# A change to a kernel

A Trainium2 kernel in Tile. Each change is traced through the code before it is run; then its result is given, and at the end why.

## The inputs

From the reference program:

~~~python
D_MODEL = 1024
BATCH = 1
SEQ = 512
DEPTH = 2
DEC_BATCH = 1
DEC_SEQ = 256
PAST_LEN = 128
D_FF = 2816
BLOCK = 128
SGU_WIDTH = 512
SGU_GROUPS = 4
SGU_GROUP_DIM = SGU_WIDTH // SGU_GROUPS
HEAD_DIM = 64
ATT_HEADS = 8
ATT_KV_HEADS = 2
ATT_REP = ATT_HEADS // ATT_KV_HEADS
WINDOW = 128
ROPE_THETA = 500000.0
ROPE_DIM = HEAD_DIM // 4
AB_IN = 2 * SGU_WIDTH + (ATT_HEADS + 2 * ATT_KV_HEADS) * HEAD_DIM
AB_OUT = SGU_WIDTH + ATT_HEADS * HEAD_DIM
NA_HEADS = 16
NA_WIDTH = NA_HEADS * HEAD_DIM
NA_KH = 8
NA_KW = 16
GRID_W = 64
EPS = 1e-6
NEG_INF = -1e30
kernel_name = "hybrid_bidir_encoder_gmlp_swa_natten_macaron"
_drawn_inputs = setup_inputs
def setup_inputs(seed: int = 0) -> dict:
    key = jax.random.key(seed)
    ks = jax.random.split(key, 40)
    d = {}
    d['x_prompt'] = jax.random.normal(ks[0], (BATCH, SEQ, D_MODEL), jnp.float32)
    d['x_sample'] = jax.random.normal(ks[1], (DEC_BATCH, DEC_SEQ, D_MODEL), jnp.float32)
    d['l0_ffn1_norm'] = _gain(ks[2], (D_MODEL,))
    d['l0_ffn1_w_gate'] = _w(ks[3], (D_MODEL, D_FF), D_MODEL)
    d['l0_ffn1_w_up'] = _w(ks[4], (D_MODEL, D_FF), D_MODEL)
    d['l0_ffn1_w_down'] = _w(ks[5], (D_FF, D_MODEL), D_FF)
    d['l0_mix_norm'] = _gain(ks[6], (D_MODEL,))
    d['l0_w_in'] = _w(ks[7], (D_MODEL, AB_IN), D_MODEL)
    d['l0_sgu_ln_g'] = _gain(ks[8], (SGU_WIDTH,))
    d['l0_sgu_ln_b'] = 0.02 * jax.random.normal(ks[9], (SGU_WIDTH,), jnp.float32)
    d['l0_sgu_w'] = _w(ks[10], (SGU_GROUPS, BLOCK, BLOCK), BLOCK)
    d['l0_sgu_b'] = _gain(ks[11], (SGU_GROUPS, BLOCK))
    d['l0_sink'] = 0.5 * jax.random.normal(ks[12], (ATT_HEADS,), jnp.float32)
    d['l0_w_out'] = _w(ks[13], (AB_OUT, D_MODEL), AB_OUT)
    d['l0_ffn2_norm'] = _gain(ks[14], (D_MODEL,))
    d['l0_ffn2_w_gate'] = _w(ks[15], (D_MODEL, D_FF), D_MODEL)
    d['l0_ffn2_w_up'] = _w(ks[16], (D_MODEL, D_FF), D_MODEL)
    d['l0_ffn2_w_down'] = _w(ks[17], (D_FF, D_MODEL), D_FF)
    d['l1_ffn1_norm'] = _gain(ks[18], (D_MODEL,))
    d['l1_ffn1_w_gate'] = _w(ks[19], (D_MODEL, D_FF), D_MODEL)
    d['l1_ffn1_w_up'] = _w(ks[20], (D_MODEL, D_FF), D_MODEL)
    d['l1_ffn1_w_down'] = _w(ks[21], (D_FF, D_MODEL), D_FF)
    d['l1_mix_norm'] = _gain(ks[22], (D_MODEL,))
    d['l1_w_qkv'] = _w(ks[23], (D_MODEL, 3 * NA_WIDTH), D_MODEL)
    d['l1_rpb'] = 0.5 * jax.random.normal(ks[24], (NA_HEADS, 2 * NA_KH - 1, 2 * NA_KW - 1), jnp.float32)
    d['l1_w_out'] = _w(ks[25], (NA_WIDTH, D_MODEL), NA_WIDTH)
    d['l1_ffn2_norm'] = _gain(ks[26], (D_MODEL,))
    d['l1_ffn2_w_gate'] = _w(ks[27], (D_MODEL, D_FF), D_MODEL)
    d['l1_ffn2_w_up'] = _w(ks[28], (D_MODEL, D_FF), D_MODEL)
    d['l1_ffn2_w_down'] = _w(ks[29], (D_FF, D_MODEL), D_FF)
    d['final_norm'] = _gain(ks[30], (D_MODEL,))
    return d
def setup_inputs(seed=0):
    import zlib
    import numpy as np
    out = dict(_drawn_inputs(seed))
    spreads = {}
    factors = {'l0_ffn1_norm': 5.576,
     'l0_mix_norm': 3.531,
     'l0_sgu_ln_g': 7.362,
     'l0_sgu_ln_b': 6.806,
     'l0_sgu_b': 6.824,
     'l0_sink': 64.0,
     'l0_ffn2_norm': 7.994,
     'l1_ffn1_norm': 8.0,
     'l1_mix_norm': 8.0,
     'l1_ffn2_norm': 31.277,
     'final_norm': 7.626,
     'l1_rpb': 4.489}
    for name, (base, spread) in spreads.items():
        noise = np.random.default_rng([zlib.crc32(name.encode()), seed]).standard_normal(out[name].shape)
        drawn = base * np.exp(spread * noise) if base else spread * noise
        out[name] = __import__('jax').numpy.asarray(drawn.astype(out[name].dtype))
    for name, factor in factors.items():
        out[name] = (out[name] * factor).astype(out[name].dtype)
    return out
~~~

## The kernel

This version passes the check below. Parts that the changes do not touch are left out, as marked.

~~~python
from contextlib import ExitStack
import numpy as np
import concourse.bass as bass
import concourse.tile as tile
from concourse import mybir
from concourse.masks import make_identity
F32 = mybir.dt.float32
F32R = mybir.dt.float32r
BF16 = mybir.dt.bfloat16
I32 = mybir.dt.int32
AF = mybir.ActivationFunctionType
ALU = mybir.AluOpType
P = 128
D = 1024
KD = D // P
FF = 2816
TA, TB = 512, 256
T = TA + TB
GROUPS = ((0, TA), (TA, T))
EPS = 1e-6
NEG = -1e30
BLOCKS = ((0, 3), (3, 6), (6, 10), (10, 14), (14, 18), (18, 22))
NORMS = ("l0_ffn1_norm", "l0_mix_norm", "l0_ffn2_norm", "l1_ffn1_norm", "l1_mix_norm", "l1_ffn2_norm", "final_norm")
PHASES = ("l0f1", "l0m", "l0f2", "l1f1", "l1m", "l1f2")
RPB_PAD = 24
RPB_W = 31 + 2 * RPB_PAD
GAP0 = 2.2
GAP1 = 2.0
QBUFS = 1
VBUFS = 9
NMASK = 8 * (24 + 32 + 24) + 4 * (40 + 40)
WSIZES = {"l0_w_in": D * 1792, "l0_w_out": D * D, "l1_w_qkv": D * 3072, "l1_w_out": D * D}
for _f in ("l0_ffn1", "l0_ffn2", "l1_ffn1", "l1_ffn2"):
    for _w in ("gate", "up", "down"):
        WSIZES[f"{_f}_w_{_w}"] = D * FF
class Trunk:
    def __init__(self, ctx, tc, aps, phases=PHASES):
# ... lines 38 to 41 left out
        self.t = 0.0
        self.chains = []
        pool = lambda name, bufs, **kw: ctx.enter_context(tc.tile_pool(name=name, bufs=bufs, **kw))
        self.cp = pool("const", 1)
# ... lines 46 to 48 left out
        self.wp = pool("w", 4)
        self.np_ = pool("norm", 1)
        self.mm = pool("mm", 4, space=bass.MemoryType.PSUM)
        self.aux = pool("aux", 4, space=bass.MemoryType.PSUM)
        self.dram = pool("spill", 1, space=bass.MemoryType.DRAM)
    def unit(self, name, k0, nk, c0, n):
        nc = self.nc
        i = len(self.units)
        self.units.append((name, k0, nk, c0, n))
        size = P * nk * n
        src = self.aps["w"][self.woff : self.woff + size].rearrange("(p f) -> p f", p=P)
        self.woff += size
        raw = self.rawp.tile([P, nk * n], F32, tag="raw", name=f"raw{i}")
        nc.sync.dma_start(raw, src)
        hi = self.wp.tile([P, nk * n], F32R, tag="whi", name=f"whi{i}")
        lo = self.wp.tile([P, nk * n], F32R, tag="wlo", name=f"wlo{i}")
        nc.scalar.copy(hi, raw)
        nc.gpsimd.tensor_tensor(out=lo, in0=raw, in1=hi.bitcast(F32), op=ALU.subtract)
        v = lambda t: t.rearrange("p (k n) -> p k n", k=nk)
        return v(hi), v(lo)
    def psum(self, pool=None, tag="mm", name=None):
        pool = pool or self.mm
        self.pi += 1
        return pool.tile([P, 512], F32, tag=tag, name=f"ps_{name or tag}{self.pi}")
    def mmul(self, out, lhsT, rhs, start, stop, **kw):
        n = 1
        for d in rhs.shape[1:]:
            n *= d
        passes = 4 if rhs.dtype == F32 else 1
        self.t += passes * max(n / 2400, 0.107)
        self.nc.tensor.matmul(out, lhsT=lhsT, rhs=rhs, start=start, stop=stop, **kw)
    def tpose(self, out, src):
        self.t += 0.113
        self.nc.tensor.transpose(out, src, self.ident)
    def spawn(self, gen, delay=0.0):
        c = [self.t + delay, gen, False]
        self.chains.append(c)
        return c
    def step(self, c):
        if not c[2]:
            try:
                c[0] = self.t + next(c[1])
            except StopIteration:
                c[2] = True
    def tick(self):
        for c in list(self.chains):
            if not c[2] and c[0] <= self.t:
                self.step(c)
        self.chains = [c for c in self.chains if not c[2]]
    def drain(self, c=None):
        todo = [c] if c else self.chains
        while any(not c[2] for c in todo):
            c = min((c for c in todo if not c[2]), key=lambda c: c[0])
            self.t = max(self.t, c[0])
            self.step(c)
        self.chains = [c for c in self.chains if not c[2]]
    def mm3(self, ps, st, mv, first, last):
        self.mmul(ps, st[0], mv[0], first, False)
        self.mmul(ps, st[0], mv[1], False, False)
        self.mmul(ps, st[1], mv[0], False, last)
        self.tick()
    def xn_cols(self, k, c0, c1):
        return self.xh[k][:, c0:c1], self.xl[k][:, c0:c1]
    def proj(self, w, j0, nk, src, g, pool=None, tag="mm", n0=0):
        ps = self.psum(pool, tag)
        self.proj_part(ps, w, j0, range(nk), src, g, n0, True, True)
        return ps
    def proj_part(self, ps, w, j0, js, src, g, n0, first, last):
        c0, c1 = GROUPS[g]
        js = list(js)
        for j in js:
            self.mm3(
                ps[:, : c1 - c0],
                (w[0][:, j, n0 : n0 + P], w[1][:, j, n0 : n0 + P]),
                (src[0][j0 + j][:, c0:c1], src[1][j0 + j][:, c0:c1]),
                first and j == js[0],
                last and j == js[-1],
            )
    def load_x(self):
        self.x = []
        for m in range(KD):
            t = self.xp.tile([P, T], F32, tag=f"x{m}", name=f"x{m}")
            self.nc.sync.dma_start(t, self.aps["x"][m])
            self.x.append(t)
    def norm_begin(self, nxt):
        self.acc = self.np_.tile([P, T], F32, tag="acc", name="acc")
        self.nxt = nxt
        if nxt[0] != "last":
            self.xh = [self.xnp.tile([P, T], F32R, tag=f"xh{k}", name=f"xh{k}") for k in range(KD)]
            self.xl = [self.xnp.tile([P, T], F32R, tag=f"xl{k}", name=f"xl{k}") for k in range(KD)]
    def norm_add(self, m, g):
        nc = self.nc
        c0, c1 = GROUPS[g]
        kind, ni = self.nxt
        x = self.x[m][:, c0:c1]
        if m == 0:
            nc.scalar.activation(self.acc[:, c0:c1], x, AF.Square)
        else:
            sq = self.np_.tile([P, TA], F32, tag="nt", name="sq", bufs=3)
            nc.scalar.activation(sq[:, : c1 - c0], x, AF.Square)
            nc.vector.tensor_tensor(out=self.acc[:, c0:c1], in0=self.acc[:, c0:c1], in1=sq[:, : c1 - c0], op=ALU.add)
        if kind in ("m0", "m1"):
            gain = self.gains[:, ni * KD + m : ni * KD + m + 1]
            hl = (self.xh[m][:, c0:c1], self.xl[m][:, c0:c1])
            for src, hi, lo in self.columns(x, *hl, g=g) if kind == "m1" else [(x, *hl)]:
                nc.scalar.activation(hi, src, AF.Copy, scale=gain)
                nc.vector.scalar_tensor_tensor(
                    out=lo, in0=src, scalar=gain, in1=hi.bitcast(F32), op0=ALU.mult, op1=ALU.subtract
                )
    def columns(self, src, *dst, g):
        src = src.rearrange("p (r c) -> p r c", c=64)
        dst = [t.rearrange("p (c r) -> p r c", c=64) for t in dst]
        if g:
            return [(src, *dst)]
        return [
            (src[:, :, 0:56], *(t[:, :, 8:64] for t in dst)),
            (src[:, :, 56:64], *(t[:, :, 0:8] for t in dst)),
        ]
    def norm_tok(self, acc, c0, c1):
        nc = self.nc
        nb = (c1 - c0) // P
        ps = self.psum(self.aux, "aux")
        for b in range(nb):
            self.mmul(ps[:, b : b + 1], acc[:, c0 + b * P : c0 + (b + 1) * P], self.ones[:, 0:1], True, True)
        sm = self.np_.tile([P, 3, 6], F32, tag="sm", name="sm", bufs=3)
        it = self.np_.tile([P, 6], I32, tag="smi", name="smi", bufs=2)
        y = sm[:, 1, :nb]
        self.rsqrt(y, ps[:, :nb], 1.0 / D, sm[:, 0, :nb], sm[:, 2, :nb], it[:, :nb])
        return y
    def norm_spread(self, y, nb):
        nc = self.nc
        diag = self.np_.tile([P, 4, P], F32, tag="nt", name="diag", bufs=3)
        for b in range(nb):
            nc.vector.tensor_scalar(
                out=diag[:, b, :], in0=self.ident, scalar1=y[:, b : b + 1], scalar2=None, op0=ALU.mult
            )
        rb = self.psum(self.aux, "aux")
        self.mmul(rb[:, : nb * P], self.ones, diag[:, :nb, :].rearrange("p b q -> p (b q)"), True, True)
        return rb
    def norm_r(self, cols):
        nc = self.nc
        yield 2.0
        acc = self.acc
        if cols:
            acc = self.np_.tile([P, T], F32, tag="accp", name="accp")
            for src, dst in self.columns(self.acc[:, 0:TA], acc[:, 0:TA], g=0):
                nc.vector.tensor_copy(dst, src)
            for src, dst in self.columns(self.acc[:, TA:T], acc[:, TA:T], g=1):
                nc.vector.tensor_copy(dst, src)
            yield 1.0
        self.ry = self.norm_tok(acc, 0, T)
        self.rt = self.np_.tile([P, T], F32, tag="rt", name="rt")
        yield 2.5
        rb = self.norm_spread(self.ry[:, 0:4], 4)
        nc.scalar.copy(self.rt[:, 0:TA], rb)
        rb = self.norm_spread(self.ry[:, 4:6], 2)
        nc.scalar.copy(self.rt[:, TA:T], rb[:, 0:TB])
    def rsqrt(self, y, src, scale, v, h, it):
        nc = self.nc
        nc.vector.tensor_scalar(out=v, in0=src, scalar1=scale, scalar2=EPS, op0=ALU.mult, op1=ALU.add)
        nc.vector.tensor_scalar(
            out=it, in0=v.bitcast(I32), scalar1=1, scalar2=None, op0=ALU.logical_shift_right
        )
        nc.vector.tensor_scalar(
            out=y.bitcast(I32), in0=it, scalar1=-1, scalar2=0x5F3759DF, op0=ALU.mult, op1=ALU.add
        )
        for _ in range(3):
# ... lines 216 to 218 left out
    def norm_apply(self, g, ni):
        nc = self.nc
        c0, c1 = GROUPS[g]
        rb = self.norm_spread(self.norm_tok(self.acc, c0, c1), (c1 - c0) // P)
        for k in range(KD):
            t = self.np_.tile([P, TA], F32, tag="nt", name="xt", bufs=3)[:, : c1 - c0]
            nc.vector.scalar_tensor_tensor(
                out=t, in0=self.x[k][:, c0:c1], scalar=self.gains[:, ni * KD + k : ni * KD + k + 1],
                in1=rb[:, : c1 - c0], op0=ALU.mult, op1=ALU.mult,
            )
            self.split(self.xh[k][:, c0:c1], self.xl[k][:, c0:c1], t)
    def split(self, hi, lo, src, lo_eng=None):
        nc = self.nc
        nc.scalar.copy(hi, src)
        (lo_eng or nc.vector).tensor_tensor(out=lo, in0=src, in1=hi.bitcast(F32), op=ALU.subtract)
    def ffn(self, pre, ni):
# ... lines 235 to 237 left out
        hp = self.ctx2.enter_context(tc.tile_pool(name=f"h_{pre}", bufs=6, reuse_waits="tile"))
        hh, hl = {}, {}
        def gate_up(f):
            wg = self.unit(pre + "_w_gate", 0, KD, f * P, P)
            wu = self.unit(pre + "_w_up", 0, KD, f * P, P)
            hh[f] = hp.tile([P, T], F32R, tag="hh", name=f"hh{f}")
            hl[f] = hp.tile([P, T], F32R, tag="hl", name=f"hl{f}")
            for g in (0, 1):
                c0, c1 = GROUPS[g]
                pg = self.proj(wg, 0, KD, (self.xh, self.xl), g)
                pu = self.proj(wu, 0, KD, (self.xh, self.xl), g)
                s = hp.tile([P, TA], F32, tag="s", name="s", bufs=2)[:, : c1 - c0]
                ht = hp.tile([P, TA], F32, tag="ht", name="ht", bufs=2)[:, : c1 - c0]
# ... lines 251 to 264 left out
        def one(m, w, g):
            c0, c1 = GROUPS[g]
            ps = self.proj(w, k0, nk, (sh, sl), g, self.aux, "aux", (m % per) * P)
            x = self.x[m][:, c0:c1]
            nc.vector.scalar_tensor_tensor(
                out=x, in0=ps[:, : c1 - c0], scalar=scale, in1=x, op0=ALU.mult, op1=ALU.add
            )
            if last:
                self.norm_add(m, g)
# ... lines 274 to 286 left out
    def spill_x(self):
        self.xd = []
        for m in range(KD):
            d = self.dram.tile([P, T], F32, tag=f"xd{len(self.units)}_{m}", name=f"xd{len(self.units)}_{m}")
            self.nc.sync.dma_start(d, self.x[m])
            self.xd.append(d)
    def mixer_out(self, name, ot, early, chain, cols=False):
        nc = self.nc
        oh = [self.xnp.tile([P, T], F32R, tag=f"xh{k}", name=f"oh{k}") for k in range(KD)]
        ol = [self.xnp.tile([P, T], F32R, tag=f"xl{k}", name=f"ol{k}") for k in range(KD)]
        self.x = [None] * KD
        def ready(k):
            for c0, c1 in GROUPS:
                self.split(oh[k][:, c0:c1], ol[k][:, c0:c1], ot[k][:, c0:c1])
            self.x[k] = self.xp.tile([P, T], F32, tag=f"x{k}", name=f"x{k}")
            nc.sync.dma_start(self.x[k], self.xd[k])
        late = [k for k in range(KD) if k not in early]
        src = (oh, ol)
        ws = [self.unit(name, 0, KD, m * P, P) for m in (0, 1)]
        for k in early:
            ready(k)
        pend = {}
        for m in (0, 1):
            for g in (0, 1):
                pend[m, g] = self.psum()
                self.proj_part(pend[m, g], ws[m], 0, early, src, g, 0, True, False)
        self.drain(chain)
        for k in late:
            ready(k)
        self.norm_begin(self.following)
        def put(m, g, ps):
            c0, c1 = GROUPS[g]
            xv, pv = self.x[m][:, c0:c1], ps[:, : c1 - c0]
            if cols:
                xv = xv.rearrange("p (r c) -> p r c", c=64)
                pv = pv.rearrange("p (c r) -> p r c", c=64)
            nc.vector.scalar_tensor_tensor(out=xv, in0=pv, scalar=1.0, in1=xv, op0=ALU.mult, op1=ALU.add)
            self.norm_add(m, g)
        for (m, g), ps in pend.items():
            self.proj_part(ps, ws[m], 0, late, src, g, 0, False, True)
            put(m, g, ps)
        later = []
        for m in range(2, KD):
            w = self.unit(name, 0, KD, m * P, P)
            put(m, 0, self.proj(w, 0, KD, src, 0))
            if m >= 4:
                later.append((m, w))
            else:
                put(m, 1, self.proj(w, 0, KD, src, 1))
        for m, w in later:
            put(m, 1, self.proj(w, 0, KD, src, 1))
    def otile(self, k):
        return self.xp.tile([P, T], F32, tag=f"x{k}", name=f"o{k}")
    def finish_rows(self, pool, n, ps_list, outs, adds, init, sink=None):
        nc = self.nc
        st = pool.tile([P, 4, 8], F32, tag="st", name="st", bufs=3)
        mx, nm, sm, ri = (st[:, i, :] for i in range(4))
        for i in range(n):
            nc.vector.tensor_tensor_reduce(
                out=outs[i], in0=ps_list[i], in1=adds[i], scale=1.0, scalar=init[i],
                op0=ALU.add, op1=ALU.max, accum_out=mx[:, i : i + 1],
            )
        nc.vector.tensor_scalar(out=nm[:, :n], in0=mx[:, :n], scalar1=-1.0, scalar2=None, op0=ALU.mult)
        for i in range(n):
            nc.scalar.activation(
                outs[i], outs[i], AF.Exp, bias=nm[:, i : i + 1], accum_out=sm[:, i : i + 1]
            )
        if sink is not None:
            nc.vector.tensor_tensor(out=ri[:, :n], in0=sink, in1=nm[:, :n], op=ALU.add)
            nc.scalar.activation(ri[:, :n], ri[:, :n], AF.Exp)
            nc.vector.tensor_tensor(out=sm[:, :n], in0=sm[:, :n], in1=ri[:, :n], op=ALU.add)
        nc.vector.reciprocal(ri[:, :n], sm[:, :n])
        for i in range(n):
            nc.vector.tensor_scalar(
                out=outs[i], in0=outs[i], scalar1=ri[:, i : i + 1], scalar2=None, op0=ALU.mult
            )
    def mixer0(self):
        nc, tc = self.nc, self.tc
        self.spill_x()
        self.spawn(self.norm_r(False))
        mp = self.ctx2.enter_context(tc.tile_pool(name="m0", bufs=1, reuse_waits="tile"))
        xs = (self.xh, self.xl)
        tmp = lambda name: mp.tile([P, TA], F32, tag="tmp", name=name, bufs=3)
        rct = mp.tile([P, T], F32, tag="rct", name="rct")
        rst = mp.tile([P, T], F32, tag="rst", name="rst")
        for t, i in ((rct, 0), (rst, 1)):
            for c0, c1 in GROUPS:
                nc.sync.dma_start(t[:, c0:c1], self.aps["rope"][i, :, : c1 - c0])
        msk = mp.tile([P, 3 * P], F32, tag="msk", name="msk")
        nc.gpsimd.dma_start(msk, self.aps["gmask"])
        sink = mp.tile([P, 8], F32, tag="sink", name="sink")
        nc.gpsimd.dma_start(sink, self.aps["sink"].partition_broadcast(P))
        lng = mp.tile([P, 512], F32, tag="lng", name="lng")
        nc.gpsimd.dma_start(lng, self.aps["ln_g"].partition_broadcast(P))
        lnb = mp.tile([P, 512], F32, tag="lnb", name="lnb")
        nc.gpsimd.dma_start(lnb, self.aps["ln_b"].partition_broadcast(P))
        sb = mp.tile([P, 512], F32, tag="sb", name="sb")
# ... lines 384 to 386 left out
        swh = mp.tile([P, 4, P], F32R, tag="swh", name="swh")
        swl = mp.tile([P, 4, P], F32R, tag="swl", name="swl")
        self.split(swh.rearrange("p g j -> p (g j)"), swl.rearrange("p g j -> p (g j)"), swr)
        swap = [i ^ 8 if i < 16 else i for i in range(32)]
        def rope_tables():
            for t in (rct, rst):
                nc.vector.tensor_tensor(out=t, in0=t, in1=self.rt, op=ALU.mult)
        def roped(ps, c0, c1):
            n = c1 - c0
            t, u = tmp("rt")[:, :n], tmp("ru")[:, :n]
            nc.vector.stream_shuffle(out=u, in_=ps[:, :n], mask=swap)
            nc.vector.tensor_tensor(out=t, in0=ps[:, :n], in1=rct[:, c0:c1], op=ALU.mult)
            nc.vector.tensor_tensor(out=u, in0=u, in1=rst[:, c0:c1], op=ALU.mult)
            nc.vector.tensor_tensor(out=t, in0=t, in1=u, op=ALU.add)
            return t
        kh = [mp.tile([P, T], F32R, tag=f"kh{g}", name=f"kh{g}") for g in (0, 1)]
        kl = [mp.tile([P, T], F32R, tag=f"kl{g}", name=f"kl{g}") for g in (0, 1)]
        vt = mp.tile([P, 6, 2, P], F32R, tag="vt", name="vt")
        wk = self.unit("l0_w_in", 0, KD, 1536, P)
        wv = self.unit("l0_w_in", 0, KD, 1664, P)
        def v_tokens(vf, b0, nb):
            yield 1.5
            ps = self.psum(self.aux, "aux")
            for b in range(nb):
                self.tpose(ps[:, b * P : (b + 1) * P], vf[:, b * P : (b + 1) * P])
            pv = ps[:, : nb * P].rearrange("p (b g d) -> p b g d", b=nb, g=2)
            hi, lo = vt[:, b0 : b0 + nb, :, 0:64], vt[:, b0 : b0 + nb, :, 64:128]
            nc.scalar.copy(hi, pv)
            nc.vector.tensor_tensor(out=lo, in0=pv, in1=hi.bitcast(F32), op=ALU.subtract)
        pkv = [(self.proj(wk, 0, KD, xs, g), self.proj(wv, 0, KD, xs, g)) for g in (0, 1)]
        rope_tables()
        for g in (0, 1):
            c0, c1 = GROUPS[g]
            t = roped(pkv[g][0], c0, c1)
            for h in (0, 1):
                self.dup_split(kh[h], kl[h], t, h, c0, c1)
            vf = tmp("vf")
            nc.vector.tensor_tensor(
                out=vf[:, : c1 - c0], in0=pkv[g][1][:, : c1 - c0], in1=self.rt[:, c0:c1], op=ALU.mult
            )
            self.spawn(v_tokens(vf, c0 // P, (c1 - c0) // P))
        ot = [self.otile(k) for k in range(KD)]
        def q_heads(kv):
            qs = [mp.tile([P, T], F32R, tag=f"q{i}", name=f"q{i}", bufs=QBUFS) for i in range(4)]
            for m in range(2):
                w = self.unit("l0_w_in", 0, KD, 1024 + (2 * kv + m) * P, P)
                for g in (0, 1):
                    c0, c1 = GROUPS[g]
                    t = roped(self.proj(w, 0, KD, xs, g), c0, c1)
                    for h in (0, 1):
                        self.q_split(qs[2 * m + h], t, h, c0, c1)
            return qs
        def score(kv, qs, n):
            lo_b, hi_b = (0, 4) if n < 4 else (4, 6)
            blks = list(range(max(n - 1, lo_b), min(n + 2, hi_b)))
            nk = len(blks)
            cols = slice(blks[0] * P, (blks[-1] + 1) * P)
            ps_list, ps = [], None
            for r in range(4):
                if nk == 3 or r % 2 == 0:
                    ps = self.psum(self.aux, "aux")
                dst = ps[:, 0 : nk * P] if nk == 3 or r % 2 == 0 else ps[:, nk * P : 2 * nk * P]
                st = qs[r][:, n * P : (n + 1) * P]
                self.mmul(dst, st, kh[kv][:, cols], True, False)
                self.mmul(dst, st, kl[kv][:, cols], False, True)
                ps_list.append(dst)
            p = [mp.tile([P, 3 * P], F32, tag="p", name="p", bufs=6) for _ in range(4)]
            m0 = (blks[0] - n + 1) * P
            add = msk[:, m0 : m0 + nk * P]
            outs = [p[r][:, : nk * P] for r in range(4)]
            self.finish_rows(
                mp, 4, ps_list, outs, [add] * 4,
                [sink[:, 4 * kv + r : 4 * kv + r + 1] for r in range(4)], sink[:, 4 * kv : 4 * kv + 4],
            )
            return kv, n, blks, p
        def turn(kv, n, blks, p):
            res = []
            for i, b in enumerate(blks):
                pt = self.psum(self.aux, "aux")
                for r in range(4):
                    self.tpose(pt[:, r * P : (r + 1) * P], p[r][:, i * P : (i + 1) * P])
                th = mp.tile([P, 512], F32R, tag="th", name="th", bufs=2)
                tl = mp.tile([P, 512], F32R, tag="tl", name="tl", bufs=2)
                self.split(th, tl, pt)
                res.append((th, tl))
            return res
        def values(kv, n, blks, tt):
            po = self.psum(self.aux, "aux")
            nk = len(blks)
            for i, b in enumerate(blks):
                self.mmul(po, vt[:, b, kv, :], tt[i][0], i == 0, False)
                self.mmul(po, vt[:, b, kv, :], tt[i][1], False, i == nk - 1)
            tb = tmp("tb")[0:64]
            nc.scalar.copy(tb, po[64:128, :])
            for r in range(4):
                o = ot[4 + 2 * kv + r // 2]
                nc.vector.tensor_tensor(
                    out=o[(r % 2) * 64 : (r % 2) * 64 + 64, n * P : (n + 1) * P],
                    in0=po[0:64, r * P : (r + 1) * P], in1=tb[:, r * P : (r + 1) * P], op=ALU.add,
                )
        qheads = {}
        def attention(gap):
            cur = None
            for kv in (0, 1):
                for n in range(6):
                    while kv not in qheads:
                        yield 0.5
                    new = score(kv, qheads[kv], n)
                    yield gap
                    if cur:
                        values(*cur[:3], tt)
                    yield gap
                    cur = new
                    tt = turn(*cur)
                    yield 0.3 * gap
            yield 1.0
            values(*cur[:3], tt)
        def sgu(n, v):
            bs = mp.tile([P, 6], F32, tag="bs", name="bs", bufs=2)
            nc.vector.bn_stats(out=bs, in_=v)
            mv = mp.tile([P, 8], F32, tag="mv", name="mv", bufs=2)
            it = mp.tile([P, 1], I32, tag="mvi", name="mvi", bufs=2)
# ... lines 509 to 515 left out
            vh = mp.tile([P, 512], F32R, tag="vhh", name="vhh")
            vl = mp.tile([P, 512], F32R, tag="vhl", name="vhl")
            self.split(vh, vl, v)
            yield 6.0
            ps = self.psum(self.aux, "aux")
            for g in range(4):
                c = slice(g * P, (g + 1) * P)
                self.mmul(ps[:, c], vh[:, c], swh[:, g, :], True, False)
                self.mmul(ps[:, c], vh[:, c], swl[:, g, :], False, False)
                self.mmul(ps[:, c], vl[:, c], swh[:, g, :], False, True)
            for g in range(4):
                c = slice(g * P, (g + 1) * P)
# ... lines 528 to 530 left out
        def vh_part():
            units = [self.unit("l0_w_in", 2 * i, 2, 512, 512) for i in range(4)]
            for n in range(6):
                ps = self.psum()
                for k in range(KD):
                    w = units[k // 2]
                    self.mm3(
                        ps, self.xn_cols(k, n * P, (n + 1) * P), (w[0][:, k % 2, :], w[1][:, k % 2, :]),
                        k == 0, k == KD - 1,
                    )
                v = tmp("vg")
                nc.scalar.activation(v, ps, AF.Gelu, scale=self.ry[:, n : n + 1])
                self.spawn(sgu(n, v))
        def u_part():
            for m in range(4):
                w = self.unit("l0_w_in", 0, KD, m * P, P)
                for g in (0, 1):
                    c0, c1 = GROUPS[g]
                    ps = self.proj(w, 0, KD, xs, g)
                    u = tmp("ug")[:, : c1 - c0]
                    nc.vector.tensor_tensor(out=u, in0=ps[:, : c1 - c0], in1=self.rt[:, c0:c1], op=ALU.mult)
                    nc.scalar.activation(u, u, AF.Gelu)
                    nc.vector.tensor_tensor(out=ot[m][:, c0:c1], in0=ot[m][:, c0:c1], in1=u, op=ALU.mult)
        qheads[0] = q_heads(0)
        att = self.spawn(attention(GAP0))
        qheads[1] = q_heads(1)
        vh_part()
        u_part()
        self.mixer_out("l0_w_out", ot, (4, 5, 0, 1, 2, 3), att)
    def q_split(self, q, src, h, c0, c1):
        nc = self.nc
        s = src[h * 64 : h * 64 + 64, : c1 - c0]
        hi = q[h * 64 : h * 64 + 64, c0:c1]
        lo = q[64 - h * 64 : 128 - h * 64, c0:c1]
        nc.scalar.activation(hi, s, AF.Copy, scale=0.125)
        nc.vector.scalar_tensor_tensor(
            out=lo, in0=s, scalar=0.125, in1=hi.bitcast(F32), op0=ALU.mult, op1=ALU.subtract
        )
    def dup_split(self, kh, kl, src, h, c0, c1):
        nc = self.nc
        a, b = slice(h * 64, h * 64 + 64), slice(64 - h * 64, 128 - h * 64)
        s = src[a, : c1 - c0]
        nc.scalar.copy(kh[a, c0:c1], s)
        nc.vector.tensor_tensor(out=kl[a, c0:c1], in0=s, in1=kh[a, c0:c1].bitcast(F32), op=ALU.subtract)
        nc.scalar.copy(kh[b, c0:c1], kh[a, c0:c1].bitcast(F32))
        nc.vector.tensor_copy(kl[b, c0:c1], kl[a, c0:c1].bitcast(F32))
    def mixer1(self):
        nc, tc = self.nc, self.tc
        self.spill_x()
        self.spawn(self.norm_r(True))
        mp = self.ctx2.enter_context(tc.tile_pool(name="m1", bufs=1, reuse_waits="tile"))
        xs = (self.xh, self.xl)
        TE = TA + 64
        mb = mp.tile([P, NMASK], BF16, tag="mb", name="mb")
        for i in range(0, NMASK, 512):
            n = min(512, NMASK - i)
            mf = mp.tile([P, 512], F32, tag="tb", name="mf")
            nc.gpsimd.dma_start(mf[:, :n], self.aps["nmask"][:, i : i + n])
            nc.vector.tensor_copy(mb[:, i : i + n], mf[:, :n])
        def bias(h):
            ba = mp.tile([P, 8, 32], F32, tag="ba", name="ba", bufs=2)
            bb = mp.tile([P, 4, 48], F32, tag="bb", name="bb", bufs=2)
            for t, nr, ncol, w in ((ba, 8, 16, 32), (bb, 4, 32, 48)):
                for r in range(nr):
                    nc.sync.dma_start(t[r::nr], self.skew[0:ncol, h, 7 - r : 7 - r + nr, 0:w])
            ba, bb = ba.rearrange("p a c -> p c a"), bb.rearrange("p a c -> p c a")
            res, o = [], 0
            for src, k0, k1 in ((ba, 8, 32), (ba, 0, 32), (ba, 0, 24), (bb, 8, 48), (bb, 0, 40)):
                n = (k1 - k0) * src.shape[2]
                a = mp.tile([P, n], F32, tag=f"add{len(res)}", name="add", bufs=2)
                v = lambda t: t.rearrange("p (c a) -> p c a", c=k1 - k0)
                nc.gpsimd.tensor_tensor(out=v(a), in0=src[:, k0:k1, :], in1=v(mb[:, o : o + n]), op=ALU.add)
                o += n
                res.append(a)
            return res
        ot = {}
        def scores(h, q, kh, kl):
            add = adds.pop(h)
            ps_list, outs, sums, p = [], [], [], []
            def score(ps, qc, c0, c1, s0, add):
                n = c1 - c0
                st = q[:, qc : qc + P]
                self.mmul(ps, st, kh[:, c0:c1], True, False)
                self.mmul(ps, st, kl[:, c0:c1], False, True)
                t = mp.tile([P, 256], F32, tag="p", name="p", bufs=9)
                if n < 256:
                    z = (0, s0) if s0 else (n, 256)
                    nc.gpsimd.memset(t[:, z[0] : z[1]], 0.0)
                p.append(t)
                ps_list.append(ps)
                outs.append(t[:, s0 : s0 + n])
                sums.append(add)
            for jj in range(2):
                ps = self.psum(self.aux, "aux")
                for j in (2 * jj, 2 * jj + 1):
                    c0, c1 = 128 * j + 64 * (j == 0), 128 * j + 256 - 64 * (j == 3)
                    score(
                        ps[:, (j % 2) * 256 : (j % 2) * 256 + c1 - c0], 128 * j + 64, c0, c1,
                        64 * (j == 0), add[(0, 1, 1, 2)[j]],
                    )
            ps = self.psum(self.aux, "aux")
            for j in range(2):
                score(
                    ps[:, j * 160 : (j + 1) * 160], TE + P * j, TE + 96 * j, TE + 96 * j + 160, 96 * j, add[3 + j]
                )
            self.finish_rows(mp, 6, ps_list, outs, sums, [-3e38] * 6)
            return p
        def split_t(src):
            pt = self.psum(self.aux, "aux")
            for i, s in enumerate(src):
                self.tpose(pt[:, i * P : (i + 1) * P], s)
            th = mp.tile([P, 512], F32R, tag="th", name="th", bufs=2)
            tl = mp.tile([P, 512], F32R, tag="tl", name="tl", bufs=2)
            self.split(th, tl, pt)
            return th, tl
        def put(h, po, c0, c1):
            n = c1 - c0
            r0 = (h % 2) * 64
            tb = mp.tile([P, 512], F32, tag="tb", name="tb")[0:64, :n]
            nc.scalar.copy(tb, po[64:128, :n])
            nc.vector.tensor_tensor(out=ot[h // 2][r0 : r0 + 64, c0:c1], in0=po[0:64, :n], in1=tb, op=ALU.add)
        lo, hi = slice(0, P), slice(P, 256)
        def turn(p):
            yield split_t([p[0][:, lo], p[3][:, hi], p[0][:, hi], p[1][:, lo]])
            yield split_t([p[1][:, hi], p[2][:, lo], p[2][:, hi], p[3][:, lo]])
            yield split_t([p[4][:, lo], p[5][:, lo], p[4][:, hi], p[5][:, hi]])
        def values_a(po, vt, hv, ii, tt):
            for i in (2 * ii, 2 * ii + 1):
                c = (i % 2) * 256
                for t in tt:
                    if i == 0:
                        dst = po.rearrange("p (j q) -> p j q", j=4)[:, 0::3, :]
                        rhs = t[:, c : c + 256].rearrange("p (j q) -> p j q", j=2)
                    else:
                        dst = po[:, (i - 1) * P : (i + 1) * P]
                        rhs = t[:, c : c + 256]
                    self.mmul(
                        dst, vt[i][:, hv, :], rhs, i == 0 and t is tt[0], i == 3 and t is tt[1], skip_group_check=True
                    )
        def values_b(po, vt, hv, tt):
            for b in range(2):
                for t in tt:
                    self.mmul(
                        po[:, 0:256], vt[4 + b][:, hv, :], t[:, b * 256 : b * 256 + 256],
                        b == 0 and t is tt[0], b == 1 and t is tt[1],
                    )
        heads, adds = [], {}
        def attention(gap):
            prev = None
            for h in range(17):
                while h < 16 and h >= len(heads):
                    yield 0.5
                if h < 16:
                    q, kh, kl, vt, hv = heads[h]
                    p = scores(h, q, kh, kl)
                    if h + 2 < 16:
                        adds[h + 2] = bias(h + 2)
                    yield gap
                if prev:
                    ph, pp, pvt, phv = prev
                    tg = turn(pp)
                    t0 = next(tg)
                    yield gap
                    t1 = next(tg)
                    po = self.psum(self.aux, "aux")
                    values_a(po, pvt, phv, 0, t0)
                    yield gap
                    t2 = next(tg)
                    values_a(po, pvt, phv, 1, t1)
                    put(ph, po, 0, TA)
                    yield gap
                    po = self.psum(self.aux, "aux")
                    values_b(po, pvt, phv, t2)
                    put(ph, po, TA, T)
                    yield gap
                prev = (h, p, vt, hv)
        adds[0], adds[1] = bias(0), bias(1)
        att = self.spawn(attention(GAP1))
        def qk(pr, defer):
            ot[pr] = self.otile(pr)
            ws = self.unit("l1_w_qkv", 0, KD, pr * P, P), self.unit("l1_w_qkv", 0, KD, 1024 + pr * P, P)
            q, kh, kl = (
                [mp.tile([P, TE + TB], F32R, tag=f"{n}{i}", name=f"{n}{i}") for i in range(2)] for n in ("q", "kh", "kl")
            )
            def put(g, which, ps):
                c0, c1 = ((0, TA), (TE, TE + TB))[g]
                t0, t1 = GROUPS[g]
                t = mp.tile([P, 512], F32, tag="qk", name="qk", bufs=2)[:, : t1 - t0]
                nc.vector.tensor_tensor(out=t, in0=ps[:, : t1 - t0], in1=self.rt[:, t0:t1], op=ALU.mult)
                for h in (0, 1):
                    if which == 0:
                        self.q_split(q[h], t, h, c0, c1)
                    else:
                        self.dup_split(kh[h], kl[h], t, h, c0, c1)
                if g == 0:
                    for h in (0, 1):
                        for d in ((q[h],), (kh[h], kl[h]))[which]:
                            nc.vector.tensor_copy(d[:, TA:TE], d[:, 0:64].bitcast(F32))
            todo = []
            for g in (0, 1):
                for which in (0, 1):
                    ps = self.proj(ws[which], 0, KD, xs, g)
                    todo.append((g, which, ps))
                    if not defer:
                        put(*todo.pop())
            for a in todo:
                put(*a)
            return [(q[h], kh[h], kl[h]) for h in (0, 1)]
        def v_heads(qd):
            wv = [self.unit("l1_w_qkv", 4 * i, 4, 2048 + qd * 256, 256) for i in range(2)]
            vt = []
            for i in range(6):
                ps = self.psum()
                for k in range(KD):
                    w = wv[k // 4]
# ... lines 746 to 750 left out
                v = mp.tile([P, 4, P], F32R, tag="vt", name="vt", bufs=VBUFS)
# ... lines 752 to 756 left out
                )
                vt.append(v)
            return vt
        for qd in range(4):
# ... lines 761 to 766 left out
    def build(self):
        nc = self.nc
        self.ident = self.cp.tile([P, P], F32, tag="ident", name="ident")
        make_identity(nc, self.ident)
        self.ones = self.cp.tile([P, P], F32, tag="ones", name="ones")
        nc.gpsimd.memset(self.ones, 1.0)
        self.gains = self.cp.tile([P, KD * len(NORMS)], F32, tag="gains", name="gains")
        nc.gpsimd.dma_start(self.gains, self.aps["gains"])
        self.load_x()
        if "l1m" in self.phases:
            self.skew = self.dram.tile([32, 16, 15, 48], F32, tag="skew", name="skew")
# ... lines 778 to 780 left out
        todo = [norms[p] for p in self.phases] + [("last", 6)]
# ... lines 782 to 785 left out
        for i, ph in enumerate(self.phases):
# ... lines 787 to 795 left out
        for g in (0, 1):
            c0, c1 = GROUPS[g]
            rb = self.norm_spread(self.norm_tok(self.acc, c0, c1), (c1 - c0) // P)
            for k in range(KD):
                y = self.np_.tile([P, TA], F32, tag="nt", name="y", bufs=3)[:, : c1 - c0]
# ... lines 801 to 805 left out
def rope_tables():
    inv = np.power(np.float32(500000.0), -np.arange(0, 16, 2, dtype=np.float32) / np.float32(16))
    ang = np.arange(TA, dtype=np.float32)[None, :] * inv[:, None].astype(np.float32)
    cos, sin = np.cos(ang).astype(np.float32), np.sin(ang).astype(np.float32)
    t = np.zeros((2, P, TA), np.float32)
    t[0] = 1.0
    for h in (0, 64):
        t[0, h : h + 8], t[0, h + 8 : h + 16] = cos, cos
        t[1, h : h + 8], t[1, h + 8 : h + 16] = -sin, sin
    return t
def gqa_mask():
    q = np.arange(P)[:, None]
    rel = np.arange(3 * P)[None, :] - P - q
    return np.where(np.abs(rel) <= P, 0.0, NEG).astype(np.float32)
def natten_masks():
    out = []
    for rows, qc, first, n in ((8, 0, 0, 24), (8, 16, 8, 32), (8, 48, 40, 24), (4, 0, 0, 40), (4, 32, 24, 40)):
        c = (qc + np.arange(P) // rows)[:, None]
        start = np.clip(c - 8, 0, 48)
        col = (first + np.arange(n * rows) // rows)[None, :]
        out.append(np.where((col >= start) & (col < start + 16), 0.0, NEG))
    return np.concatenate(out, axis=1).astype(np.float32)
def trace(nc, phases=PHASES):
    aps = {}
    inp = lambda n, s: aps.__setitem__(n, nc.dram_tensor(f"in_{n}", s, F32, kind="ExternalInput").ap())
    inp("x", (KD, P, T))
    inp("w", (sum(WSIZES.values()),))
    inp("gains", (P, KD * len(NORMS)))
    inp("rope", (2, P, TA))
    inp("gmask", (P, 3 * P))
    inp("nmask", (P, NMASK))
    inp("sink", (8,))
    inp("ln_g", (512,))
    inp("ln_b", (512,))
    inp("sgu_b", (512,))
    inp("sgu_w", (P, 4, P))
    inp("rpb", (16, 15, RPB_W))
    aps["y"] = nc.dram_tensor("out_y", (KD, P, T), F32, kind="ExternalOutput").ap()
    with tile.TileContext(nc) as tc:
        with ExitStack() as ctx:
            t = Trunk(ctx, tc, aps, phases)
            with tc.manual_schedule(engines={mybir.EngineType.PE}):
                t.build()
    return t.units
# ... lines 850 to 853 left out
    for name, k0, nk, c0, n in units:
# ... lines 855 to 875 left out
def kernel(**inputs):
    import concourse.bacc as bacc
    from concourse.bass_utils import run_bass_kernel_spmd
    i = {k: np.asarray(v) for k, v in inputs.items()}
    nc = bacc.Bacc("TRN2", target_bir_lowering=False, num_devices=1)
    units = trace(nc)
    r = run_bass_kernel_spmd(nc, [layout(units, i)], core_ids=[0])
    y = r.results[0]["out_y"].reshape(D, T).T
    return np.ascontiguousarray(y[:TA])[None], np.ascontiguousarray(y[TA:])[None]
~~~

## The check

Each version is built for the chip and then run in the instruction-level simulator with its race detector on. The run must end, and the outputs must be finite and agree with the reference within bounds. A version can fail by a data race, a semaphore race, a deadlock, NaN or inf, wrong values, a read of memory that it has not written, or a refusal by the build. The simulator fills memory that was never written with NaN and refuses most reads of bytes that still belong to an earlier tile. Tile gives a tile its slot at its first write; tiles of one tag take their slots in the order in which the code first writes them, while other ready work may be reordered; a deadlock over slots is found when the kernel is built. The race detector takes semaphore waits and drains, with what follows from them, as order. Queue order serves between TensorE's matmuls and transposes, except in the row-tile case below; on another engine it does not order a compute instruction's write after an earlier compute instruction's read, whatever the distance. It also counts as data races, when nothing orders them, two engines on one PSUM bank and 32-partition quadrant, reads included; two matmuls from different row tiles of one tiling mode into one bank and quadrant; and two Pool instructions in which different Q7 cores both read or both write the same 16 partitions, the cores being counted from each operand's start partition. A wait on an engine's compute instruction covers its earlier compute instructions. Most reads of SBUF or PSUM bytes last written under another tensor's name are refused, padding included.

## Change 1, to the kernel above

~~~diff
--- before.py
+++ after.py
@@ -24,8 +24,8 @@
 PHASES = ("l0f1", "l0m", "l0f2", "l1f1", "l1m", "l1f2")
 RPB_PAD = 24
 RPB_W = 31 + 2 * RPB_PAD
-GAP0 = 2.2
-GAP1 = 2.0
+GAP0 = 3.2
+GAPS1 = (1.2, 1.2, 1.0, 3.0, 4.0)
 QBUFS = 1
 VBUFS = 9
 NMASK = 8 * (24 + 32 + 24) + 4 * (40 + 40)
@@ -675,37 +675,38 @@
                         b == 0 and t is tt[0], b == 1 and t is tt[1],
                     )
         heads, adds = [], {}
-        def attention(gap):
+        def attention():
             prev = None
             for h in range(17):
                 while h < 16 and h >= len(heads):
                     yield 0.5
+                if prev:
+                    ph, pp, pvt, phv = prev
+                    tg = turn(pp)
+                    t0 = next(tg)
+                    yield GAPS1[0]
+                    t1 = next(tg)
+                    po = self.psum(self.aux, "aux")
+                    values_a(po, pvt, phv, 0, t0)
+                    yield GAPS1[1]
+                    t2 = next(tg)
+                    values_a(po, pvt, phv, 1, t1)
+                    put(ph, po, 0, TA)
+                    yield GAPS1[2]
                 if h < 16:
                     q, kh, kl, vt, hv = heads[h]
                     p = scores(h, q, kh, kl)
                     if h + 2 < 16:
                         adds[h + 2] = bias(h + 2)
-                    yield gap
+                    yield GAPS1[3]
                 if prev:
-                    ph, pp, pvt, phv = prev
-                    tg = turn(pp)
-                    t0 = next(tg)
-                    yield gap
-                    t1 = next(tg)
-                    po = self.psum(self.aux, "aux")
-                    values_a(po, pvt, phv, 0, t0)
-                    yield gap
-                    t2 = next(tg)
-                    values_a(po, pvt, phv, 1, t1)
-                    put(ph, po, 0, TA)
-                    yield gap
                     po = self.psum(self.aux, "aux")
                     values_b(po, pvt, phv, t2)
                     put(ph, po, TA, T)
-                    yield gap
+                    yield GAPS1[4]
                 prev = (h, p, vt, hv)
         adds[0], adds[1] = bias(0), bias(1)
-        att = self.spawn(attention(GAP1))
+        att = self.spawn(attention())
         def qk(pr, defer):
             ot[pr] = self.otile(pr)
             ws = self.unit("l1_w_qkv", 0, KD, pr * P, P), self.unit("l1_w_qkv", 0, KD, 1024 + pr * P, P)
~~~

### Trace

1. The diff in order.
 - Constants: `GAP0` goes from 2.2 to 3.2, and it is passed to `attention(GAP0)` in `mixer0`. `GAP1 = 2.0` becomes `GAPS1`. No buffer changes, but the places where attention matmuls enter the PE program move. The tags concerned are `q0..q3` (bufs=QBUFS=1), `tmp` (3), `mm` (4 PSUM tiles), `aux` (4) and `p` (6).
 - `mixer1.attention`: `turn(prev)` and both `values_a` now come before `scores(h)`; `values_b` stays after it. Tags: `p` (9), `th`/`tl` (2), `aux` (4), `tb` (1), `vt` (9), `add*` (2).
 - Spawn: `attention()` takes no argument.

2. `mixer1`, tile lifetimes. `turn(pp)` reads all six old `p` tiles before `scores(h)` makes six new ones, so 9 slots suffice. For `th`/`tl`, t0 is consumed by `values_a(..., 0, t0)` before `t2 = next(tg)` needs its slot, t1 is consumed right after t2 is made, and t2 alone stays live over `scores`. The next head's t0 takes t1's slot. At h=0 `prev` is None and both guards skip. At h=16 `scores` is skipped and `t2` is still set for `values_b`. `p` keeps head 15's list, which is not used again. `adds[h + 2]` still follows `adds.pop(h)`. These lifetimes close.

3. How the gaps act. `c[0] = self.t + next(c[1])` reads `self.t` before the generator runs, so a step's own PE time counts inside its gap. In `mixer1` the gaps total 10.4 against about 3.9 of own work, so about 6.5 plus rounding of main-stream time pass per head. The main stream gives one head about 11.5 (two pairs at 15.4 plus one `v_heads`, about 15.4, over four heads). The chain still keeps up. The driver at lines 761 to 766 is left out, so the exact margin is not claimed.

4. `mixer0`: can the larger gap move a score behind something that needs it? PE is under `manual_schedule`, so it follows the traced order. `qs = [mp.tile(... tag=f"q{i}" ... bufs=QBUFS)]` has one slot, so the first write into the kv=1 `q` tiles waits for every reader of the kv=0 ones. The last reader is `score(0, qs, 5)`, called s5 below.

5. What piles up while kv=1 `q` cannot be written? `q_heads(1)` makes four projections. Each `roped` takes `ru` and `rt` from `tmp` (3 slots).
 - Projection 1: `ru` is freed, `rt` is held because `q_split` waits for the slot.
 - Projection 2: the same, so two `rt` tiles are held.
 - Projection 3: `ru` takes the third slot and waits for the add. `rt` has no slot, so `in0=ps[:, :n]` is never read and its `mm` tile stays held.
 - Projection 4: `ru` has no slot, so its `mm` tile stays held.
 - `vh_part` n=0 and n=1: `v = tmp("vg")` has no slot, so two more `mm` tiles stay held.
 All four `mm` tiles are then held. The first matmul of `vh_part` n=2 cannot start until s5 has run. s5 must therefore stand before it in PE order.

6. The deadline in main-stream time M, with M=0 at `att = self.spawn(...)`. One `mm3` costs 3·512/2400 = 0.64 at 512 columns and 3·0.107 = 0.321 at 256. Projections end at 5.12, 7.688, 12.808 and 15.376. `vh_part` n=0 ends at 20.496 and n=1 at 25.616. So s5 must be issued by M=25.616. Ticks come only after an `mm3`.

7. Step costs. `score` takes 8 matmuls: 0.856 for two blocks, 1.28 for three. `turn` takes 0.904 or 1.356, `values` 0.853 or 1.28. The block counts for n=0..5 are 2, 3, 3, 2, 2, 2. The earlier gap of 2.2 calibrates the model:
 - s0 at 0.64, empty step at 2.56, turn0 at 5.12.
 - s1 at 5.44, values0 at 6.40, turn1 at 8.33.
 - s2 at 8.97, values1 at 10.25, turn2 at 11.53.
 - s3 at 12.17, values2 at 13.77, turn3 at 14.73.
 - s4 at 15.06, values3 at 16.66, turn4 at 18.58.
 - s5 at 19.22, which is 6.4 before the deadline. This agrees with the version that passes.

8. The new gap of 3.2, with the short one at 0.96:
 - s0 at 0.64; 3.2−0.856 leads to 2.98, tick 3.20, an empty step.
 - turn0 due at 6.40, tick 6.40; s1 at tick 6.73.
 - values0 due at 8.65, tick 8.97; turn1 due at 11.32, tick 11.53.
 - s2 at 12.17; values1 due at 14.09, tick 14.09; turn2 due at 16.01, tick 16.02.
 - s3 at 16.66; values2 due at 19.00, tick 19.22; turn3 at 21.14.
 - s4 at 21.78; values3 due at 24.12, tick 24.34; turn4 due at 26.68, tick 26.90.
 - s5 at 27.54.
 Near ties, where missed, only make it later. s5 is traced after three `mm3` calls of `vh_part` n=2, which begins at 25.616.

9. Could another path break the wait? The `sgu` chain is spawned at M=20.5 and reads `vg`, which has no slot; its steps do not release a `q` tile. Its omitted lines likely do not read kv=0 `qs`, which `qheads[0]` holds and which, once filled, only `score` takes on the printed lines. The values' `tb` tiles also come from `tmp` and queue behind the blocked `rt`, which frees nothing. DVE and ACT may reorder ready work, but nothing they could run frees an `mm` tile. PE follows the traced order under `manual_schedule`, so s5 cannot overtake; the Trainium skill's TensorE page also says MATMULs start and complete in program order, only LDWEIGHTS being pulled ahead.

10. The cycle: `vh_part` n=2 matmul waits for an `mm` slot; the slot waits for `tmp`; `tmp` waits for `q_split` into kv=1 `q`; that waits for release of kv=0 `q`; that waits for s5; s5 stands behind the n=2 matmul on PE.

11. Weighing. The `mixer1` reorder appears sound on its printed lines. The `GAP0` change moves s5 from 6.4 before the deadline to 1.9 past it. The cycle is over slots, so the build should find it before anything runs. The remaining doubt is in the hand count of ticks. The forecast is a deadlock in `mixer0`.

Verdict before the run: it deadlocks (chance of passing: 12 in 100).

### Result

The version deadlocked.

~~~text
DeadlockException: Deadlock detected!
Tile q0_4979 (needed by I-5052, InstActivation from kernel.py::565) is waiting for a slot of tag 'q0' (without tag= or offset=, a tile's tag is its name) of pool 'm0' (bufs=1); all of that tag's slots are held by q0_4811.
Tile q1_4980 (needed by I-5054, InstActivation from kernel.py::565) is waiting for a slot of tag 'q1' (without tag= or offset=, a tile's tag is its name) of pool 'm0' (bufs=1); all of that tag's slots are held by q1_4812.
Tile x4_6639 (needed by I-6640, InstDMACopy from kernel.py::302) is waiting for a slot of tag 'x4' (without tag= or offset=, a tile's tag is its name) of pool 'x' (bufs=1); all of that tag's slots are held by o4_4807.
Tile x5_6645 (needed by I-6646, InstDMACopy from kernel.py::302) is waiting for a slot of tag 'x5' (without tag= or offset=, a tile's tag is its name) of pool 'x' (bufs=1); all of that tag's slots are held by o5_4808.
Tile rt_5246 (needed by I-5249, InstTensorTensor from kernel.py::398) is waiting for a slot of tag 'tmp' of pool 'm0' (bufs=3); all of that tag's slots are held by rt_5046, rt_5133, ru_5247.
Tile whi78_6116 (needed by I-6118, InstTensorCopy from kernel.py::65) is waiting for a slot of tag 'whi' of pool 'w' (bufs=4); all of that tag's slots are held by whi74_5306, whi75_5312, whi76_5318, whi77_5324.
Tile raw81_6543 (needed by I-6544, InstDMACopy from kernel.py::62) is waiting for a slot of tag 'raw' of pool 'raw' (bufs=3); all of that tag's slots are held by raw78_6114, raw79_6314, raw80_6450.
If the tiles on a line above must be live at the same time, raise bufs= for their tag or give some of them another tag.
  line 882, in kernel: units = trace(nc)
  line 845, in trace: with tile.TileContext(nc) as tc:
~~~

## Trying a fix

Steps 5 to 10 already found this: `q0_4979` and `q1_4980` wait on `q0_4811` and `q1_4812`, and `rt_5246` finds the three `tmp` slots under `rt_5046`, `rt_5133`, `ru_5247`. Moving `vh_part()` ahead of `q_heads(1)` gives `score(0, qs, 5)` time while keeping `GAP0 = 3.2`.

~~~diff
--- before.py
+++ after.py
@@ -554,6 +554,6 @@
         qheads[0] = q_heads(0)
         att = self.spawn(attention(GAP0))
+        vh_part()
         qheads[1] = q_heads(1)
-        vh_part()
         u_part()
         self.mixer_out("l0_w_out", ot, (4, 5, 0, 1, 2, 3), att)
~~~

`vh_part` adds about 30.7 of main-stream time and writes no `q` tile, so the last kv=0 score, due near 27, should precede the kv=1 projections; their old pile-up leaves roughly another 15 of room. No space is added, and weights follow unit order. Attention ends later, but `mixer_out` drains it before using tiles 6 and 7. Left-out `sgu` lines, and a `mixer1` fault hidden behind this one, are the main risks. Chance of passing: 72 in 100.

The patched version passed the check.

The run confirms that both new gaps and the `mixer1` reorder pass once `vh_part()` comes first; it was not run on a chip, and neither hunk was tested alone. The patch cures the fault. It gives up the overlap of kv=1 attention with `vh_part`. The try understated the room after `vh_part`: the four `mm` tiles fill only with the four kv=1 projections and the first two of `u_part`, not all at the projections, so the room is about 15.4 + 7.7 = 23. The order still rests on counted time: nothing forces `score` with n=5 of kv=0 before `q_heads(1)`.

## Why change 1 failed

The deciding rule comes from the message and the code: a slot is held until its readers have run, while PE follows traced order. So the last reader of a single-slot tile, if it is on PE as here, must be traced before the first matmul that depends on that slot being free. With 2.2 the score came about 6.4 before the deadline of 25.616, and only that margin of simulated time protected these lines.

On a chip. The build stops while the instructions are being ordered, so no program exists and nothing reaches a chip.

The trace in hindsight. Step 8 decided it, with steps 5 and 10. The times in steps 6 to 8 recount correctly from the printed lines, with `sgu(0)` left out of the count.

Step 9 is false in "The values' `tb` tiles also come from `tmp` and queue behind the blocked `rt`": values0, at 8.97, is traced before the third `roped` at 12.81, so its `tb` goes first.

Step 9 also overlooked `sgu(0)`, whose matmuls need `vh` from the blocked `vg`. With only the printed `yield 6.0`, they come due by 25.43, on or before the 25.616 tick. They would likely block PE first, and put s5 near 26.90 instead of 27.54, still late. Lines of `sgu` are left out.

The tick-count doubt is settled by the deadlock. The `mixer1` reorder passed in the patched version, but was not run on its own.

To carry over. When a delay constant moves matmuls in a manually ordered PE stream, count where the last reader of each single-slot tile lands against the first PE instruction that needs something blocked behind that slot, including those of other spawned chains.
